# A change to a kernel

A Trainium2 kernel in Tile for eight cores. Each change is traced through the code before it is run; then its result is given, and at the end why.

## The inputs

From the reference program:

~~~python
D_MODEL = 1024
BATCH = 1
SEQ = 256
DEPTH = 1
MOBA_HEAD_DIM = 64
MOBA_HEADS = (D_MODEL // 2) // MOBA_HEAD_DIM
MOBA_WIDTH = MOBA_HEADS * MOBA_HEAD_DIM
MOBA_BLOCK = 256
MOBA_TOPK = 3
Q_BLOCK = 128
GLA_HEADS = 4
GLA_VAL_DIM = (D_MODEL // 2) // GLA_HEADS
GLA_KEY_DIM = GLA_VAL_DIM // 2
GLA_VWIDTH = GLA_HEADS * GLA_VAL_DIM
GLA_KWIDTH = GLA_HEADS * GLA_KEY_DIM
GLA_GATE_RANK = 16
GLA_GATE_TAU = 16.0
GLA_CHUNK = 64
MIX_WIDTH = MOBA_WIDTH + GLA_VWIDTH
IN_COLS = 3 * MOBA_WIDTH + 2 * GLA_KWIDTH + 2 * GLA_VWIDTH + GLA_GATE_RANK
D_FF = 256 * ((8 * D_MODEL // 3 + 255) // 256)
CONV_WIDTH = 3
ROPE_THETA = 10000.0
EPS = 1e-6
kernel_name = "hymba_moba_gla_convglu"
_drawn_inputs = setup_float32
def setup_float32(seed: int = 0) -> dict:
    key = jax.random.key(0)
    ks = jax.random.split(key, 16)
    f32 = jnp.float32
    D, L = D_MODEL, DEPTH
    nrm = lambda k, shape, fan: jax.random.normal(k, shape, f32) * (fan ** -0.5)
    return {
        "x": jax.random.normal(ks[0], (BATCH, SEQ, D), f32),
        "attn_norm_g": 1.0 + 0.02 * jax.random.normal(ks[1], (L, D), f32),
        "w_in": nrm(ks[2], (L, D, IN_COLS), D),
        "w_gate_up": nrm(ks[3], (L, GLA_GATE_RANK, GLA_KWIDTH), GLA_GATE_RANK),
        "b_gate": 0.1 * jax.random.normal(ks[4], (L, GLA_KWIDTH), f32),
        "gla_norm_g": 1.0 + 0.02 * jax.random.normal(ks[5], (L, GLA_HEADS, GLA_VAL_DIM), f32),
        "w_out": nrm(ks[6], (L, MIX_WIDTH, D), MIX_WIDTH),
        "ffn_norm_g": 1.0 + 0.02 * jax.random.normal(ks[7], (L, D), f32),
        "w_ffn_up": nrm(ks[8], (L, D, 2 * D_FF), D),
        "conv_w": nrm(ks[9], (L, CONV_WIDTH, 2 * D_FF), CONV_WIDTH),
        "conv_b": 0.02 * jax.random.normal(ks[10], (L, 2 * D_FF), f32),
        "w_ffn_down": nrm(ks[11], (L, D_FF, D), D_FF),
        "final_norm_g": 1.0 + 0.02 * jax.random.normal(ks[12], (D,), f32),
    }
def setup_float32(seed=0):
    import zlib
    import numpy as np
    out = dict(_drawn_inputs(seed))
    spreads = {}
    factors = {'attn_norm_g': 2.83,
     'b_gate': 3.184,
     'gla_norm_g': 6.462,
     'ffn_norm_g': 4.105,
     'conv_b': 4.192,
     'final_norm_g': 2.892}
    for name, (base, spread) in spreads.items():
        noise = np.random.default_rng([zlib.crc32(name.encode()), seed]).standard_normal(out[name].shape)
        drawn = base * np.exp(spread * noise) if base else spread * noise
        out[name] = __import__('jax').numpy.asarray(drawn.astype(out[name].dtype))
    for name, factor in factors.items():
        out[name] = (out[name] * factor).astype(out[name].dtype)
    return out
def setup_inputs():
    return {k: jnp.asarray(v).astype(jnp.bfloat16) for k, v in setup_float32(0).items()}
~~~

## The kernel

This version passes the check below.

~~~python
import contextlib
import numpy as np
import ml_dtypes
import concourse.bass as bass
from concourse import mybir
BF = mybir.dt.bfloat16
F32 = mybir.dt.float32
AF = mybir.ActivationFunctionType
OP = mybir.AluOpType
AX = mybir.AxisListType
RG = [list(range(8))]
S = 256
EPS = 1e-6
FT = [(0, 128), (128, 128), (256, 96)]
def input_shard_spec():
    ax = ("core_a", "core_b", "hbm")
    return {"w_out": (None, None, ax), "w_ffn_down": (None, ax, None)}
def _consts():
    bf = ml_dtypes.bfloat16
    p = np.arange(128)[:, None]
    n = np.arange(128)[None, :]
    dup = (p % 64 == n % 64).astype(np.float32)
    pos = np.arange(S, dtype=np.float64)[None, :]
    d = np.arange(128)[:, None] % 64
    inv = 1.0 / (10000.0 ** ((d % 32) / 32.0))
    ang = pos * inv
    cs = np.where(p < 64, np.cos(ang), np.where(d < 32, -np.sin(ang), np.sin(ang)))
    sel = [(4 * (p % 16) + q == np.arange(64)[None, :]).astype(np.float32) for q in range(4)]
    k = np.arange(64)
    blk = np.where(k[:, None] // 4 == k[None, :] // 4, 1.0 / 1024, 0.0).astype(np.float32)
    return (np.concatenate([dup, cs], 1).astype(bf),
            np.concatenate(sel, 1).astype(bf), blk)
def kernel(tc, ins, outs):
    nc = tc.nc
    dcs_np, sel_np, blk_np = _consts()
    dcs_d = nc.inline_tensor(dcs_np, name="c_dcs")
    sel_d = nc.inline_tensor(sel_np, name="c_sel")
    blk_d = nc.inline_tensor(blk_np, name="c_blk")
    pe, ve, ac, gp, sy = nc.tensor, nc.vector, nc.scalar, nc.gpsimd, nc.sync
    w_in = ins["w_in"][0].rearrange("(k p) c -> p k c", p=128)
    x_d = ins["x"][0]
    ET = mybir.EngineType
    with tc.sbuf_pool(name="sb", bufs=1) as P, tc.psum_pool(name="ps", bufs=1) as Q, \
            tc.manual_schedule(engines={ET.PE, ET.Activation, ET.DVE, ET.SP, ET.Pool}), contextlib.ExitStack() as stack:
        def sb(shape, dt, name):
            return P.tile(shape, dt, name=name)
        def ps(shape, dt, name, bank):
            return Q.tile(shape, dt, name=name, tag=f"b{bank}")
        xin = [sb([128, 1024], BF, f"x{i}") for i in range(2)]
        prm = sb([8, 128], BF, "prm")
        dcs = sb([128, 384], BF, "dcs")
        wA = sb([128, 8, 16], BF, "wA")
        wB = sb([128, 8, 2, 64], BF, "wB")
        wD = sb([128, 8, 2, 128], BF, "wD")
        wC = sb([128, 8, 4, 64], BF, "wC")
        gup = sb([17, 64], BF, "gup")
        gB = sb([128, 64], BF, "gB")
        sy.dma_start(out=xin[0][:], in_=x_d[0:128, :])
        pid = sy.partition_id()
        o64 = pid * 64
        hh = pid // 2
        oth = (hh * 4 + 1 - pid) * 64
        ac.dma_start(out=prm[:], in_=ins["attn_norm_g"][0].rearrange("(k p) -> k p", p=128))
        ac.dma_start(out=xin[1][:], in_=x_d[128:256, :])
        ac.preload_act_table_set("natural_log_exp_and_others")
        sy.dma_start(out=wA[:], in_=w_in[:, :, 3072:3088])
        sy.dma_start(out=wB[:, :, 0, :], in_=w_in[:, :, bass.ds(hh * 64 + 1536, 64)])
        sy.dma_start(out=wB[:, :, 1, :], in_=w_in[:, :, bass.ds(hh * 64 + 1792, 64)])
        sy.dma_start(out=gup[0:16, :], in_=ins["w_gate_up"][0][:, bass.ds(hh * 64, 64)])
        sy.dma_start(out=gup[16:17, :], in_=ins["b_gate"][:, bass.ds(hh * 64, 64)])
        sy.dma_start(out=wD[:, :, 1, 0:64], in_=w_in[:, :, bass.ds(o64 + 512, 64)])
        sy.dma_start(out=dcs[:], in_=dcs_d[:])
        sy.dma_start(out=wD[:, :, 0, 0:64], in_=w_in[:, :, bass.ds(o64, 64)])
        sy.dma_start(out=wC[:, :, 0, :], in_=w_in[:, :, bass.ds(o64 + 2560, 64)])
        sy.dma_start(out=wC[:, :, 1, :], in_=w_in[:, :, bass.ds(o64 + 2048, 64)])
        sy.dma_start(out=wC[:, :, 2, :], in_=w_in[:, :, bass.ds(oth + 2048, 64)])
        sy.dma_start(out=wC[:, :, 3, :], in_=w_in[:, :, bass.ds(o64 + 1024, 64)])
        gcol = sb([128, 1], BF, "gcol")
        sy.dma_start(out=gB[:], in_=ins["gla_norm_g"].rearrange("o h d -> o (h d)")[0, bass.ds(o64, 64)].partition_broadcast(128))
        wO = sb([128, 8, 128], BF, "wO")
        wo_d = ins["w_out"][0].rearrange("(s r q) d -> s q r d", s=2, q=64)
        for s in range(2):
            sy.dma_start(out=wO[s * 64:(s + 1) * 64], in_=wo_d[s])
        sy.dma_start(out=gcol[:], in_=ins["ffn_norm_g"].rearrange("o d -> d o")[bass.ds(pid * 128, 128), :])
        cvr = sb([8, 352], BF, "cvr")
        sy.dma_start(out=cvr[0:6, :], in_=ins["conv_w"][0].rearrange("j (h c) -> (j h) c", h=2)[:, bass.ds(pid * 352, 352)])
        sy.dma_start(out=cvr[6:8, :], in_=ins["conv_b"].rearrange("o (h c) -> (o h) c", h=2)[:, bass.ds(pid * 352, 352)])
        wU = [sb([128, 4, 2, 352], BF, f"wU{k}") for k in range(2)]
        wu_d = ins["w_ffn_up"][0].rearrange("(k p) (h c) -> p k h c", p=128, h=2)
        def load_up(k, h):
            sy.dma_start(out=wU[k][:, :, h, :], in_=wu_d[:, k * 4:k * 4 + 4, h, bass.ds(pid * 352, 352)])
        load_up(0, 0)
        load_up(0, 1)
        load_up(1, 0)
        load_up(1, 1)
        wF = sb([128, 3, 1024], BF, "wF")
        wf_d = ins["w_ffn_down"][0]
        sel = sb([128, 256], BF, "sel")
        blk = sb([64, 64], F32, "blk")
        fg = sb([64, 256], BF, "fg")
        dup, cs = dcs[:, 0:128], dcs[:, 128:384]
        one = sb([128, 128], BF, "one")
        ve.memset(one[:], 1.0)
        wrm = sb([128, 512], BF, "wrm")
        ve.memset(wrm[:], 0.0)
        eps = sb([128, 1], F32, "eps")
        ve.memset(eps[:], EPS)
        inv1k = sb([128, 1], BF, "inv1k")
        ve.memset(inv1k[:], 1.0 / 1024)
        lr = sb([17, 256], BF, "lr")
        ve.memset(lr[:], 1.0)
        c18 = sb([128, 192], BF, "c18")
        ve.memset(c18[:], 0.125)
        ident = sb([128, 128], BF, "ident")
        U = sb([128, 128], BF, "U")
        Bm = sb([128, 128], BF, "Bm")
        Dm = sb([128, 128], BF, "Dm")
        mneg = sb([128, 128], BF, "mneg")
        kh = sb([128, 4, 256], BF, "kh")
        msk = sb([128, 2, 192], BF, "msk")
        hs = [sb([128, 2, 258], BF, f"hs{t}") for t in range(3)]
        xz = [sb([128, 8, 16, 4], BF, f"xz{a}") for a in range(2)]
        xsl = sb([128, 2, 128], BF, "xsl")
        cR = sb([128, 256], F32, "cR")
        R = sb([128, 256], F32, "R")
        gp.affine_select(ident[:], one[:], [[1, 128]], OP.is_equal, 0.0, base=0, channel_multiplier=-1)
        gp.affine_select(U[:], one[:], [[1, 128]], OP.is_ge, 0.0, base=0, channel_multiplier=-1)
        gp.affine_select(Bm[:], one[:], [[32, 4], [0, 32]], OP.is_ge, 0.0, base=15, channel_multiplier=-1)
        gp.tensor_tensor(Dm[:], U[:], Bm[:], OP.subtract)
        gp.affine_select(mneg[:], wrm[:, 0:128], [[-1, 128]], OP.is_ge, 1e30, base=0, channel_multiplier=1)
        for h in range(4):
            ve.memset(kh[:, h], 0.0)
        gp.tensor_copy(wD[:, :, 1, 64:96], wD[:, :, 1, 32:64])
        gp.tensor_copy(wD[:, :, 1, 96:128], wD[:, :, 1, 0:32])
        gp.tensor_copy(wD[:, :, 0, 64:96], wD[:, :, 0, 32:64])
        gp.tensor_copy(wD[:, :, 0, 96:128], wD[:, :, 0, 0:32])
        for r in range(2):
            gp.affine_select(msk[:, r, 0:128], c18[:, 0:128], [[64, 4], [1, 32]], OP.is_ge, 0.0, base=32 * r,
                             channel_multiplier=-1)
            gp.affine_select(msk[:, r, 128:192], c18[:, 0:64], [[64, 2], [1, 32]], OP.is_ge, 0.0, base=32 * r,
                             channel_multiplier=-1)
        for t in range(3):
            gp.memset(hs[t][:, :, 0:2], 0.0)
        for a in range(2):
            gp.memset(xz[a][:], 0.0)
        def warm(n, bank):
            w = ps([128, 512], F32, f"wm{nc.next_id()}", bank)
            for _ in range(n):
                pe.matmul(w[:], lhsT=wrm[:, 0:128], rhs=wrm[:], start=True, stop=True)
        warm(4, 5)
        ss = sb([128, 2], F32, "ss")
        rs = sb([128, 2], F32, "rs")
        junk = sb([128, 1024], BF, "junk")
        xT = sb([128, 8, 256], BF, "xT")
        gat = sb([128, 8], F32, "gat")
        pg = ps([128, 8], BF, "pg", 7)
        pxT = [[ps([128, 4, 128], BF, f"pxT{i}{b}", ((0, 1), (3, 4))[i][b]) for b in range(2)] for i in range(2)]
        pxU = ps([128, 2, 128], BF, "pxU", 6)
        def tr(i, k):
            pe.transpose(pxU[:, k - 6, :] if i == 1 and k >= 6 else pxT[i][k // 4][:, k % 4, :], xin[i][:, k * 128:(k + 1) * 128], ident[:])
        def ev(i, b):
            ve.tensor_tensor(xT[:, 4 * b:4 * b + 4, i * 128:(i + 1) * 128], pxT[i][b][:],
                             gat[:, 4 * b:4 * b + 4].unsqueeze(2).to_broadcast([128, 4, 128]), OP.mult)
        pe.transpose(pg[:], prm[0:8, :], ident[0:8, 0:8])
        ve.tensor_copy(gat[:], pg[:])
        for i in range(2):
            for k in range(8):
                tr(i, k)
            ac.activation(junk[:], xin[i][:], AF.Square, accum_out=ss[:, i:i + 1])
        ev(0, 0)
        ev(0, 1)
        ev(1, 0)
        ve.tensor_tensor(xT[:, 4:6, 128:256], pxT[1][1][:, 0:2, :],
                         gat[:, 4:6].unsqueeze(2).to_broadcast([128, 2, 128]), OP.mult)
        def evk(k):
            ac.activation(xT[:, k, 128:256], pxU[:, k - 6, :], AF.Copy, scale=gat[:, k:k + 1])
        lms = sb([128, 2], F32, "lms")
        rs16 = sb([128, 2], BF, "rs16")
        nrs = sb([128, 2], F32, "nrs")
        ac.activation(lms[:], ss[:], AF.Ln, bias=eps[:], scale=1.0 / 1024)
        evk(6)
        ac.activation(rs16[:], lms[:], AF.Exp, scale=-0.5)
        evk(7)
        ac.activation(rs[:], lms[:], AF.Exp, scale=-0.5)
        R_p = ps([128, 256], F32, "R_p", 7)
        lz = ps([16, 256], F32, "lz", 2)
        def lzm(i, ks):
            for k in ks:
                pe.matmul(lz[:, i * 128:(i + 1) * 128], lhsT=wA[:, k, :], rhs=xT[:, k, i * 128:(i + 1) * 128],
                          start=(k == 0), stop=(k == 7))
        lzm(0, range(8))
        lzm(1, range(4))
        for i in range(2):
            pe.matmul(R_p[:, i * 128:(i + 1) * 128], lhsT=rs16[:, i:i + 1].to_broadcast([128, 128]), rhs=ident[:], start=True, stop=True)
        lzm(1, range(4, 8))
        ac.copy(R[:], R_p[:])
        ve.tensor_tensor(lr[0:16, :], lz[:], R[0:16, :], OP.mult)
        qk = [ps([128, 256], F32, f"qk{s}", (2, 4)[s]) for s in range(2)]
        def proj(s, ks):
            for k in ks:
                pe.matmul(qk[s][:], lhsT=wD[:, k, s, :], rhs=xT[:, k, :], start=(k == 0), stop=(k == 7))
        gqk = ps([128, 256], F32, "gqk", 3)
        def gproj(ks):
            for k in ks:
                pe.matmul(gqk[:], lhsT=wB[:, k].rearrange("p s c -> p (s c)"), rhs=xT[:, k, :], start=(k == 0), stop=(k == 7))
        za = sb([128, 2, 64], F32, "za")
        q2 = sb([128, 256], BF, "q2")
        k2 = sb([128, 256], BF, "k2")
        kr = sb([128, 256], BF, "kr")
        ls = sb([128, 2, 2, 64], BF, "ls")
        gqs = sb([128, 256], BF, "gqs")
        rf = sb([128, 4], F32, "rf")
        qx = sb([128, 256], BF, "qx")
        kx = sb([128, 4, 256], BF, "kx")
        qh = sb([128, 256], BF, "qh")
        mx = sb([128, 2], F32, "mx")
        sm = sb([128, 2], F32, "sm")
        pr = sb([128, 384], BF, "pr")
        vn = sb([128, 2, 192], BF, "vn")
        ex = sb([128, 2, 64], F32, "ex")
        gs = sb([128, 2, 64], F32, "gs")
        AT = sb([128, 6, 2, 32], BF, "AT")
        ATf = AT[:].rearrange("p j r t -> p (j r t)")
        osq = sb([128, 2, 128], BF, "osq")
        ors = sb([128, 2], F32, "ors")
        yn = sb([128, 2, 128], BF, "yn")
        yT = sb([128, 256], BF, "yT")
        pt = sb([128, 384], BF, "pt")
        hv = [slice(i * 128, (i + 1) * 128) for i in range(2)]
        Y = sb([128, 8, 256], BF, "Y")
        X1 = sb([128, 8, 256], BF, "X1")
        SSs = [sb([128, 8], F32, f"SS{i}") for i in range(2)]
        xr = sb([128, 8, 32], BF, "xr")
        drs = [sb([128, 1024], BF, f"drecv{a}") for a in range(2)]
        FGs = [sb([64, 8, 256], BF, f"FG{a}") for a in range(2)]
        cc = stack.enter_context(tc.collective(
            replica_groups=RG, shared_outs=[t[:] for t in (Y, X1, *SSs, xr, *drs, *FGs)], sems=16))
        gproj(range(5))
        zn = ps([128, 2, 64], F32, "zn", 7)
        for i in range(2):
            pe.matmul(zn[:, i, :], lhsT=lr[:, i * 128:(i + 1) * 128], rhs=gup[:], start=True, stop=True)
        gproj(range(5, 8))
        ve.tensor_tensor(cR[:], cs, R[:], OP.mult)
        ac.activation(za[:], zn[:], AF.Abs)
        ac.activation(za[:], za[:], AF.Exp, scale=-1.0)
        ac.activation(za[:], za[:], AF.Ln, bias=1.0)
        ve.tensor_tensor(gqs[:], gqk[:], R[:], OP.mult)
        ve.tensor_scalar(nrs[:], rs[:], -1.0, None, OP.mult)
        ve.tensor_scalar(lms[:], lms[:], -0.5, None, OP.mult)
        proj(1, range(5))
        gd = [ps([128, 256], F32, f"gd{s}", (0, 6)[s]) for s in range(2)]
        for s in (0, 1):
            hs_ = slice(64 * s, 64 * s + 64)
            pe.matmul(gd[s][:], lhsT=dup[hs_, :], rhs=gqs[hs_, :], start=True, stop=True)
        proj(1, range(5, 8))
        for i in range(2):
            ve.scalar_tensor_tensor(ls[:, i], zn[:, i].unsqueeze(1).to_broadcast([128, 2, 64]), 0.0,
                                    za[:, i].unsqueeze(1).to_broadcast([128, 2, 64]), OP.min, OP.subtract)
        ve.tensor_tensor(k2[:], qk[1][:], cR[:], OP.mult)
        G = ps([128, 2, 256], F32, "G", 1)
        l0, l1 = [ls[:, i].rearrange("p c d -> p (c d)") for i in range(2)]
        pe.matmul(G[:, 0, 0:128], lhsT=l0, rhs=U[:], start=True, stop=True)
        pe.matmul(G[:, 0, 128:256], lhsT=l0, rhs=one[:], start=True, stop=False)
        pe.matmul(G[:, 0, 128:256], lhsT=l1, rhs=U[:], start=False, stop=True)
        pe.matmul(G[:, 1, 0:128], lhsT=l0, rhs=Dm[:], start=True, stop=True)
        pe.matmul(G[:, 1, 128:256], lhsT=l1, rhs=Dm[:], start=True, stop=True)
        proj(0, range(4))
        kd = ps([128, 256], F32, "kd", 5)
        pe.matmul(kd[:], lhsT=dup, rhs=k2[:], start=True, stop=True)
        proj(0, range(4, 8))
        G4 = G[:, 0].rearrange("p (j r t) -> p j r t", j=4, r=2)
        for r in range(2):
            lo = slice(64 * r, 64 * r + 64)
            ac.activation(rf[lo, :], G4[lo, :, r, 15], AF.Copy, scale=1.0 / 16)
        ac.activation(qx[:], G[:, 1], AF.Exp, scale=1.0 / 16)
        def kexp(j):
            n = 64 * (j + 1)
            ac.activation(kx[:, j, 0:n], G[:, 0, 0:n], AF.Exp, bias=rf[:, j:j + 1], scale=-1.0 / 16)
        def khat(j):
            n = 64 * (j + 1)
            ve.tensor_tensor(kh[:, j, 0:n], gd[1][:, 0:n], kx[:, j, 0:n], OP.mult)
        sc = [ps([128, 128 * (i + 1)], F32, f"sc{i}", (4, 2)[i]) for i in range(2)]
        def smax(i):
            ve.tensor_reduce(mx[:, i:i + 1], sc[i][:], AX.X, OP.min)
        def sexp(i):
            ac.activation(pr[:, 128 * i:128 * (2 * i + 1)], sc[i][:], AF.Exp, bias=mx[:, i:i + 1], scale=-1.0,
                          accum_out=sm[:, i:i + 1])
        vr_p = [ps([128, 256], F32, f"vr_p{i}", (7, 0)[i]) for i in range(2)]
        def vproj(i, ks=range(8)):
            for k in ks:
                pe.matmul(vr_p[i][:], lhsT=xT[:, k, i * 128:(i + 1) * 128],
                          rhs=wC[:, k].rearrange("p s c -> p (s c)"), start=(k == 0), stop=(k == 7))
        pA = [ps([128, 192], F32, f"pA{r}", (3, 5)[r]) for r in range(2)]
        def gscore(jc):
            for j, c in jc:
                for r in range(2):
                    lo = slice(64 * r, 64 * r + 64)
                    b = 2 * j + r
                    pe.matmul(pA[r][:, c * 32:(c + 1) * 32], lhsT=kh[lo, j, 128 * (c // 4):128 * (c // 4) + 128],
                              rhs=qh[lo, b * 32:(b + 1) * 32], start=True, stop=True)
        def amask(c0, c1):
            for r in range(2):
                ve.tensor_tensor(AT[:, c0:c1, r, :], pA[r][:, c0 * 32:c1 * 32].rearrange("p (j t) -> p j t", t=32),
                                 msk[:, r, c0 * 32:c1 * 32].rearrange("p (j t) -> p j t", t=32), OP.mult)
        def gateexp(i):
            ac.activation(ex[:, i], vr_p[i][:, 0:64], AF.Exp, scale=nrs[:, i:i + 1])
        def gates(i):
            ve.tensor_tensor(gs[:, i], vr_p[i][:, 0:64], gB[:], OP.mult)
        def vals(i):
            ac.activation(vn[:, i], vr_p[i][:, 64:256], AF.Copy, scale=rs[:, i:i + 1])
        def gmul(i):
            gp.tensor_tensor(gs[:, i], gs[:, i], ex[:, i], OP.mult)
        oy = [ps([128, (192, 128)[i]], F32, f"oy{i}", (1, 7)[i]) for i in range(2)]
        def osquare(i):
            ac.activation(osq[:, i], oy[i][:, 0:128], AF.Square, accum_out=ors[:, i:i + 1])
        def ors_ln(i):
            ac.activation(ors[:, i:i + 1], ors[:, i:i + 1], AF.Ln, bias=eps[:], scale=1.0 / 128)
        def ors_exp(i):
            ac.activation(ors[:, i:i + 1], ors[:, i:i + 1], AF.Exp, bias=lms[:, i:i + 1], scale=-0.5)
        def gatelog(i):
            ac.activation(ex[:, i], ex[:, i], AF.Ln, bias=1.0)
        def gatesig(i):
            ac.activation(ex[:, i], ex[:, i], AF.Exp, scale=-1.0)
        def ynat(i):
            ve.scalar_tensor_tensor(yn[:, i, 64:128], oy[i][:, 0:64], ors[:, i:i + 1], gs[:, i], OP.mult, OP.mult)
        def ymoba(i):
            ve.tensor_scalar(yn[:, i, 0:64], oy[i][:, 128:192], sm[:, i:i + 1], None, OP.mult)
        kexp(0)
        kexp(1)
        ac.copy(kr[:], kd[:])
        ve.tensor_tensor(qh[:], gd[0][:], qx[:], OP.mult)
        khat(0)
        khat(1)
        ve.scalar_tensor_tensor(q2[:], qk[0][:], -0.125, cR[:], OP.mult, OP.mult)
        kexp(2)
        kexp(3)
        khat(2)
        vproj(0, range(4))
        gscore(((0, 0), (1, 1)))
        vproj(0, range(4, 8))
        amask(0, 2)
        khat(3)
        pe.matmul(sc[0][:], lhsT=ident[:], rhs=mneg[:], start=True, stop=False)
        pe.matmul(sc[0][:], lhsT=q2[:, 0:128], rhs=kr[:, 0:128], start=False, stop=True)
        pe.matmul(sc[1][:, 128:256], lhsT=ident[:], rhs=mneg[:], start=True, stop=False)
        pe.matmul(sc[1][:, 128:256], lhsT=q2[:, 128:256], rhs=kr[:, 128:256], start=False, stop=True)
        pe.matmul(sc[1][:, 0:128], lhsT=q2[:, 128:256], rhs=kr[:, 0:128], start=True, stop=True)
        gscore(((2, 2), (2, 4), (3, 3), (3, 5)))
        vals(0)
        gateexp(0)
        smax(0)
        smax(1)
        sexp(0)
        gatelog(0)
        vproj(1, range(2))
        pe.matmul(oy[0][:, 0:128], lhsT=ATf[:, 0:128], rhs=vn[:, 0, 0:128], start=True, stop=True)
        vproj(1, range(2, 4))
        pt_p = ps([128, 128], BF, "pt_p", 6)
        pt_q = ps([128, 256], BF, "pt_q", 4)
        pe.transpose(pt_p[:], pr[:, 0:128], ident[:])
        vproj(1, range(4, 8))
        osquare(0)
        amask(2, 6)
        gates(0)
        ve.tensor_copy(pt[:, 0:128], pt_p[:])
        ve.reciprocal(sm[:, 0:1], sm[:, 0:1])
        ors_ln(0)
        gatesig(0)
        ors_exp(0)
        ve.tensor_tensor(gs[:, 0], gs[:, 0], ex[:, 0], OP.mult)
        ac.activation(vn[:, 1, 0:128], vr_p[1][:, 64:192], AF.Copy, scale=rs[:, 1:2])
        sexp(1)
        gateexp(1)
        pe.matmul(oy[0][:, 128:192], lhsT=pt[:, 0:128], rhs=vn[:, 0, 128:192], start=True, stop=True)
        ymoba(0)
        ynat(0)
        ve.tensor_scalar(vn[:, 1, 128:192], vr_p[1][:, 192:256], rs[:, 1:2], None, OP.mult)
        pe.matmul(oy[1][:], lhsT=ATf[:, 128:256], rhs=vn[:, 0, 0:128], start=True, stop=False)
        pe.matmul(oy[1][:], lhsT=ATf[:, 256:384], rhs=vn[:, 1, 0:128], start=False, stop=True)
        yTp = ps([128, 256], BF, "yTp", 6)
        x1p = [ps([128, 128], F32, f"x1p{i}", (5, 3)[i]) for i in range(2)]
        gpid = gp.partition_id()
        for i in range(2):
            gp.tensor_copy(xsl[:, i, :], xin[i][:, bass.ds(gpid * 128, 128)])
        pe.transpose(yTp[:, hv[0]], yn[:, 0], ident[:])
        for b in (1, 2):
            pe.transpose(pt_q[:, (b - 1) * 128:b * 128], pr[:, b * 128:(b + 1) * 128], ident[:])
        ve.tensor_copy(yT[:, hv[0]], yTp[:, hv[0]])
        gates(1)
        ve.tensor_copy(pt[:, 128:384], pt_q[:])
        osquare(1)
        gatelog(1)
        ors_ln(1)
        gatesig(1)
        ors_exp(1)
        warm(1, 2)
        om1 = ps([128, 64], F32, "om1", 0)
        pe.matmul(om1[:], lhsT=pt[:, 128:256], rhs=vn[:, 0, 128:192], start=True, stop=False)
        pe.matmul(om1[:], lhsT=pt[:, 256:384], rhs=vn[:, 1, 128:192], start=False, stop=True)
        ve.reciprocal(sm[:, 1:2], sm[:, 1:2])
        ve.tensor_tensor(gs[:, 1], gs[:, 1], ex[:, 1], OP.mult)
        ac.activation(yn[:, 1, 0:64], om1[:], AF.Copy, scale=sm[:, 1:2])
        ynat(1)
        warm(2, 2)
        for i in range(2):
            pe.matmul(x1p[i][:], lhsT=xsl[:, i, :], rhs=ident[:], start=True, stop=False)
        pe.transpose(yTp[:, hv[1]], yn[:, 1], ident[:])
        ve.tensor_copy(yT[:, hv[1]], yTp[:, hv[1]])
        ac.preload_act_table_set("abs_reciprocal_sqrt_and_small")
        gcf = sb([128, 1], F32, "gcf")
        def send(i, out, in_, **kw):
            n = cc.remote_dma_broadcast_einops(out, in_, remote_sem=cc.sems[i], **kw)
            cc.wait_inc(cc.sems[i], n, acquire=[out])
        for i in range(2):
            send((0, 9)[i], Y[:, :, hv[i]], yT[:, hv[i]], repeat="R p f -> S p R f")
        ve.tensor_copy(gcf[:], gcol[:])
        x1g = sb([128, 256], BF, "x1g")
        sqs = sb([128, 256], BF, "sqs")
        x1o = sb([128, 256], BF, "x1o")
        ssp = ps([128, 2], F32, "ssp", 4)
        sso = [sb([128, 1], F32, f"sso{i}") for i in range(2)]
        def rowsq(i):
            pe.matmul(ssp[:, i:i + 1], lhsT=sqs[:, hv[i]], rhs=inv1k[:], start=True, stop=True)
            ve.tensor_copy(sso[i][:], ssp[:, i:i + 1])
        def outproj(i):
            for r in range(8):
                pe.matmul(x1p[i][:], lhsT=wO[:, r, :], rhs=Y[:, r, hv[i]], start=False, stop=(r == 7))
        def x1out(i):
            for b in range(2 - i):
                n = 128 // (2 - i)
                ve.tensor_scalar(x1g[:, i * 128 + b * n:i * 128 + (b + 1) * n], x1p[i][:, b * n:(b + 1) * n], gcf[:], None, OP.mult)
            ac.activation(sqs[:, hv[i]], x1p[i][:], AF.Square)
        outproj(0)
        x1out(0)
        cvT = sb([128, 3, 8], F32, "cvT")
        cvp = ps([128, 3, 8], BF, "cvp", 7)
        for t, (c0, cn) in enumerate(FT):
            pe.transpose(cvp[0:cn, t, :], cvr[:, c0:c0 + cn], ident[0:8, 0:8])
        ve.tensor_copy(cvT[:, 0:2, :], cvp[:, 0:2, :])
        ve.tensor_copy(cvT[0:96, 2, :], cvp[0:96, 2, :])
        def cv(t, j, h):
            cn = FT[t][1]
            return cvT[0:cn, t, j * 2 + h:j * 2 + h + 1]
        dg = [None] + [sb([FT[t][1], 2, 3, FT[t][1]], BF, f"dg{t}") for t in (1, 2)]
        def diag(t, j):
            cn = FT[t][1]
            ve.tensor_scalar(dg[t][:, 0, j, :], ident[0:cn, 0:cn], cv(t, j, 0), None, OP.mult)
        for j in range(3):
            diag(1, j)
        warm(2, 0)
        outproj(1)
        rowsq(0)
        x1out(1)
        for i in range(2):
            ac.copy(x1o[:, hv[i]], x1p[i][:])
        for i, sl in ((1, slice(0, 64)), (10, slice(64, 128)), (3, None), (2, hv[1])):
            if sl is None:
                send(i, SSs[0][:].unsqueeze(2), sso[0][:], repeat="R p f -> S p R f")
            else:
                send(i, X1[:, :, sl], x1g[:, sl], repeat="R p f -> S p R f")
        hT = [sb([128, 256], BF, f"hT{t}") for t in range(3)]
        hps = [[ps([128, 2, 128], F32, f"hp{t}{b}", (t, 6 - t)[b]) for b in range(2)] for t in range(2)]
        hp2 = [ps([128, 256], F32, f"hp2{h}", (2, 0)[h]) for h in range(2)]
        def hreg(t, h, lo, n):
            cn = FT[t][1]
            return hp2[h][0:cn, lo:lo + n] if t == 2 else hps[t][lo // 128][:, h, lo % 128:lo % 128 + n]
        def up(t, lo, n, hs_=(0, 1), ks=range(8)):
            c0, cn = FT[t]
            for h in hs_:
                for k in ks:
                    pe.matmul(hreg(t, h, lo, n), lhsT=wU[k // 4][:, k % 4, h, c0:c0 + cn], rhs=X1[:, k, lo:lo + n],
                              start=(k == 0), stop=(k == 7))
        up(0, 0, 64)
        up(0, 64, 64)
        tot = [sb([128, 1], F32, f"tot{i}") for i in range(2)]
        def rsum(i):
            ve.tensor_reduce(tot[i][:], SSs[i][:], AX.X, OP.add)
        rsum(0)
        rowsq(1)
        send(12, SSs[1][:].unsqueeze(2), sso[1][:], repeat="R p f -> S p R f")
        send(4, xr[:], x1o[:], rearrange="R d (S t) -> S d R t", sizes=dict(t=32))
        for a in range(2):
            for q in range(4):
                gp.tensor_copy(xz[a][:, 2 * q:2 * q + 2, :, q], xr[:, 2 * q:2 * q + 2, 16 * a:16 * a + 16])
        ve.memset(wF[0:1, :, 0:1], 0.0)
        for h in range(2):
            for j in range(3):
                ve.tensor_scalar(dg[2][:, h, j, :], ident[0:96, 0:96], cv(2, j, h), None, OP.mult)
        for t, (c0, cn) in enumerate(FT):
            sy.dma_start(out=wF[0:cn, t, :], in_=wf_d[c0:c0 + cn, :])
        sy.dma_start(out=sel[:], in_=sel_d[:])
        sy.dma_start(out=blk[:], in_=blk_d[:])
        sy.dma_start(out=fg[:], in_=ins["final_norm_g"].rearrange("(q j) -> q j", q=4).partition_broadcast(16))
        tot16 = [sb([128, 1], BF, f"tot16{i}") for i in range(2)]
        rbp = ps([128, 256], F32, "rbp", 7)
        rb = sb([128, 256], F32, "rb")
        def rstd(i):
            ac.activation(tot16[i][:], tot[i][:], AF.Abs_reciprocal_sqrt, bias=eps[:])
        def rbc(i):
            pe.matmul(rbp[:, hv[i]], lhsT=tot16[i][:].to_broadcast([128, 128]), rhs=ident[:], start=True, stop=True)
            ve.tensor_copy(rb[:, hv[i]], rbp[:, hv[i]])
        def scale(t, hs_, lo, n):
            cn = FT[t][1]
            if t == 2:
                ve.tensor_tensor(hs[t][0:cn, hs_, 2:258], hreg(t, hs_, 0, 256), rb[0:cn, :], OP.mult)
                return
            ve.tensor_tensor(hs[t][0:cn, hs_, 2 + lo:2 + lo + n], hreg(t, hs_, lo, n),
                             rb[0:cn, lo:lo + n].unsqueeze(1).to_broadcast([cn, 2, n]), OP.mult)
        gts = [sb([128, 256], BF, f"gt{t}") for t in range(3)]
        def silu(t, g, vbias):
            cn = FT[t][1]
            ac.activation(gts[t][0:cn, :], g, AF.Silu, bias=cv(t, 3, 0) if vbias else 0.0)
        def gate(t, v):
            cn = FT[t][1]
            v4, g4 = [y.rearrange("p (s a t) -> p s a t", a=2, t=16) for y in (v, gts[t][0:cn, :])]
            o4 = hT[t][0:cn, :].rearrange("p (a s t) -> p s a t", a=2, t=16)
            if t < 2:
                ve.tensor_tensor(o4, v4, g4, OP.mult)
            else:
                for a in range(2):
                    ve.scalar_tensor_tensor(o4[:, :, a, :], v4[:, :, a, :], cv(t, 3, 1), g4[:, :, a, :], OP.add, OP.mult)
        both = slice(0, 2)
        rstd(0)
        up(1, 0, 128, (0,))
        up(1, 0, 128, (1,), range(6))
        rbc(0)
        up(1, 0, 128, (1,), range(6, 8))
        rsum(1)
        rstd(1)
        scale(0, both, 0, 128)
        ac.preload_act_table_set("silu_and_others")
        up(0, 128, 128, (0,))
        up(0, 128, 128, (1,))
        scale(1, both, 0, 128)
        rbc(1)
        scale(0, both, 128, 128)
        up(1, 128, 128)
        up(2, 0, 256)
        cg = sb([128, 256], BF, "cg")
        cw = [sb([128, 3, 256], BF, f"cw{t}") for t in range(2)]
        def taps(t, js=(2, 1, 0)):
            for j in js:
                if j == 2:
                    ac.activation(cw[t][:, j, :], hs[t][:, 1, j:j + 256], AF.Identity, bias=cv(t, 3, 1), scale=cv(t, j, 1))
                else:
                    ac.activation(cw[t][:, j, :], hs[t][:, 1, j:j + 256], AF.Copy, scale=cv(t, j, 1))
        def tapsum(t, js=(1, 0)):
            for j in js:
                ve.tensor_tensor(cw[t][:, 2, :], cw[t][:, 2, :], cw[t][:, j, :], OP.add)
        ve.tensor_scalar(cg[:], hs[0][:, 0, 2:258], cv(0, 2, 0), cv(0, 3, 0), OP.mult, OP.add)
        ve.scalar_tensor_tensor(cg[:], hs[0][:, 0, 1:257], cv(0, 1, 0), cg[:], OP.mult, OP.add)
        scale(1, both, 128, 128)
        ve.scalar_tensor_tensor(cg[:], hs[0][:, 0, 0:256], cv(0, 0, 0), cg[:], OP.mult, OP.add)
        taps(0)
        taps(1, (2,))
        silu(0, cg[:], False)
        taps(1, (1, 0))
        tapsum(0, (1,))
        scale(2, 0, 0, 256)
        tapsum(0, (0,))
        gate(0, cw[0][:, 2, :])
        scale(2, 1, 0, 256)
        hc1 = ps([128, 256], F32, "hc1", 7)
        hc2 = [ps([96, 256], F32, f"hc2{h}", 1 + h) for h in range(2)]
        def conv_pe(t, hs_):
            for h in hs_:
                for j in range(3):
                    pe.matmul((hc1 if t == 1 else hc2[h])[:], lhsT=dg[t][:, h, j, :], rhs=hs[t][0:FT[t][1], h, j:j + 256], start=(j == 0), stop=(j == 2))
        dps = [[ps([128, 512], F32, f"dp{a}{h}", ((3, 4), (5, 6))[a][h]) for h in range(2)] for a in range(2)]
        def down(t, a, hs_=(0, 1)):
            cn = FT[t][1]
            for h in hs_:
                pe.matmul(dps[a][h][:], lhsT=hT[t][0:cn, a * 128:(a + 1) * 128], rhs=wF[0:cn, t, h * 512:(h + 1) * 512],
                          start=(t == 0), stop=(t == 2))
        conv_pe(1, (0,))
        conv_pe(2, (0,))
        down(0, 0)
        conv_pe(2, (1,))
        down(0, 1)
        tapsum(1)
        silu(1, hc1[:], True)
        gate(1, cw[1][:, 2, :])
        silu(2, hc2[0][:], True)
        ac.preload_act_table_set("abs_reciprocal_sqrt_and_small")
        gate(2, hc2[1][:])
        for t, a, h in ((1, 0, 0), (1, 0, 1), (2, 0, 0), (2, 0, 1), (1, 1, 0), (2, 1, 0), (1, 1, 1), (2, 1, 1)):
            down(t, a, (h,))
        fin = [ps([64, 256], F32, f"fin{a}", 1 + a) for a in range(2)]
        def resid(a, rs_):
            for r in rs_:
                pe.matmul(fin[a][:, (r % 2) * 128:(r % 2) * 128 + 128], lhsT=xz[a][:, r].rearrange("p t q -> p (t q)"),
                          rhs=ident[:], start=(r == 0), stop=False)
        resid(0, range(8))
        od = outs[0][0].rearrange("(s a t) (q j) -> a (t q) s j", s=8, a=2, q=4)
        for a in range(2):
            ds_ = sb([128, 1024], BF, f"dsend{a}")
            ve.tensor_copy(ds_[:, 0:512], dps[a][0][:])
            ac.copy(ds_[:, 512:1024], dps[a][1][:])
            for h in (slice(0, 512), slice(512, 1024)):
                send(((5, 14), (6, 13))[a][h.start // 512], drs[a][:, h], ds_[:, h], rearrange="R (S t) d -> S (R t) d", sizes=dict(t=16))
        fs = [sb([64, 1], F32, f"fs{a}") for a in range(2)]
        fr = [sb([64, 1], F32, f"fr{a}") for a in range(2)]
        ft = [ps([64, 1], F32, f"ft{a}", (7, 0)[a]) for a in range(2)]
        fj = [sb([64, 256], BF, f"fj{a}") for a in range(2)]
        fo = [sb([64, 256], BF, f"fo{a}") for a in range(2)]
        fw = [sb([64, 256], BF, f"fw{a}") for a in range(2)]
        def fsum(a, qs):
            for q in qs:
                pe.matmul(fin[a][:], lhsT=sel[:, q * 64:(q + 1) * 64], rhs=drs[a][:, q * 256:(q + 1) * 256], start=False, stop=(q == 3))
        def fsq(a):
            ac.activation(fj[a][:], fin[a][:], AF.Square, accum_out=fs[a][:])
        def fmean(a):
            pe.matmul(ft[a][:], lhsT=blk[:], rhs=fs[a][:], start=True, stop=True)
        def frstd(a):
            ac.activation(fr[a][:], ft[a][:], AF.Abs_reciprocal_sqrt, bias=eps[0:64])
        fsum(0, range(2))
        resid(1, range(2))
        fsum(0, range(2, 4))
        fsq(0)
        ve.tensor_tensor(fw[0][:], fin[0][:], fg[:], OP.mult)
        resid(1, range(2, 8))
        fsum(1, range(2))
        fmean(0)
        fsum(1, range(2, 4))
        frstd(0)
        ve.tensor_scalar(fo[0][:], fw[0][:], fr[0][:], None, OP.mult)
        fsq(1)
        ve.tensor_tensor(fw[1][:], fin[1][:], fg[:], OP.mult)
        fmean(1)
        frstd(1)
        ve.tensor_scalar(fo[1][:], fw[1][:], fr[1][:], None, OP.mult)
        for a, i, p0, p1, q in ((0, 7, 0, 32, sy), (0, 15, 32, 64, ac), (1, 8, 0, 32, sy), (1, 11, 32, 64, ac)):
            send(i, FGs[a][p0:p1], fo[a][p0:p1], repeat="R p f -> S p R f")
            q.dma_start(out=od[a, p0:p1], in_=FGs[a][p0:p1])
~~~

## The check

Each version is built for the chip and then run in the instruction-level simulator with its race detector on. The run must end, and the outputs must be finite and agree with the reference within bounds. A version can fail by a data race, a semaphore race, a deadlock, NaN or inf, wrong values, a read of memory that it has not written, or a refusal by the build. The simulator fills memory that was never written with NaN and refuses most reads of bytes that still belong to an earlier tile. Tile gives a tile its slot at its first write; tiles of one tag take their slots in the order in which the code first writes them, while other ready work may be reordered; a deadlock over slots is found when the kernel is built. The race detector takes semaphore waits and drains, with what follows from them, as order. Queue order serves between TensorE's matmuls and transposes, except in the row-tile case below; on another engine it does not order a compute instruction's write after an earlier compute instruction's read, whatever the distance. It also counts as data races, when nothing orders them, two engines on one PSUM bank and 32-partition quadrant, reads included; two matmuls from different row tiles of one tiling mode into one bank and quadrant; and two Pool instructions in which different Q7 cores both read or both write the same 16 partitions, the cores being counted from each operand's start partition. A wait on an engine's compute instruction covers its earlier compute instructions. Most reads of SBUF or PSUM bytes last written under another tensor's name are refused, padding included.

## Change 1, to the kernel above

~~~diff
--- before.py
+++ after.py
@@ -234,7 +234,7 @@
         drs = [sb([128, 1024], BF, f"drecv{a}") for a in range(2)]
         FGs = [sb([64, 8, 256], BF, f"FG{a}") for a in range(2)]
         cc = stack.enter_context(tc.collective(
-            replica_groups=RG, shared_outs=[t[:] for t in (Y, X1, *SSs, xr, *drs, *FGs)], sems=16))
+            replica_groups=RG, shared_outs=[t[:] for t in (Y, X1, *SSs, xr, *drs, *FGs)], sems=18))
         gproj(range(5))
         zn = ps([128, 2, 64], F32, "zn", 7)
         for i in range(2):
@@ -374,21 +374,22 @@
         pe.matmul(oy[0][:, 128:192], lhsT=pt[:, 0:128], rhs=vn[:, 0, 128:192], start=True, stop=True)
         ymoba(0)
         ynat(0)
-        ve.tensor_scalar(vn[:, 1, 128:192], vr_p[1][:, 192:256], rs[:, 1:2], None, OP.mult)
         pe.matmul(oy[1][:], lhsT=ATf[:, 128:256], rhs=vn[:, 0, 0:128], start=True, stop=False)
         pe.matmul(oy[1][:], lhsT=ATf[:, 256:384], rhs=vn[:, 1, 0:128], start=False, stop=True)
         yTp = ps([128, 256], BF, "yTp", 6)
-        x1p = [ps([128, 128], F32, f"x1p{i}", (5, 3)[i]) for i in range(2)]
+        qv = [slice(q * 64, (q + 1) * 64) for q in range(4)]
+        x1p = [ps([128, 64], F32, f"x1p{q}", (5, 1, 3, 0)[q]) for q in range(4)]
         gpid = gp.partition_id()
         for i in range(2):
             gp.tensor_copy(xsl[:, i, :], xin[i][:, bass.ds(gpid * 128, 128)])
         pe.transpose(yTp[:, hv[0]], yn[:, 0], ident[:])
         for b in (1, 2):
             pe.transpose(pt_q[:, (b - 1) * 128:b * 128], pr[:, b * 128:(b + 1) * 128], ident[:])
+        osquare(1)
         ve.tensor_copy(yT[:, hv[0]], yTp[:, hv[0]])
         gates(1)
         ve.tensor_copy(pt[:, 128:384], pt_q[:])
-        osquare(1)
+        ve.tensor_scalar(vn[:, 1, 128:192], vr_p[1][:, 192:256], rs[:, 1:2], None, OP.mult)
         gatelog(1)
         ors_ln(1)
         gatesig(1)
@@ -402,8 +403,8 @@
         ac.activation(yn[:, 1, 0:64], om1[:], AF.Copy, scale=sm[:, 1:2])
         ynat(1)
         warm(2, 2)
-        for i in range(2):
-            pe.matmul(x1p[i][:], lhsT=xsl[:, i, :], rhs=ident[:], start=True, stop=False)
+        for q in range(4):
+            pe.matmul(x1p[q][:], lhsT=xsl[:, q // 2, :], rhs=ident[:, qv[q % 2]], start=True, stop=False)
         pe.transpose(yTp[:, hv[1]], yn[:, 1], ident[:])
         ve.tensor_copy(yT[:, hv[1]], yTp[:, hv[1]])
         ac.preload_act_table_set("abs_reciprocal_sqrt_and_small")
@@ -411,8 +412,8 @@
         def send(i, out, in_, **kw):
             n = cc.remote_dma_broadcast_einops(out, in_, remote_sem=cc.sems[i], **kw)
             cc.wait_inc(cc.sems[i], n, acquire=[out])
-        for i in range(2):
-            send((0, 9)[i], Y[:, :, hv[i]], yT[:, hv[i]], repeat="R p f -> S p R f")
+        for q in range(4):
+            send((0, 9, 16, 17)[q], Y[:, :, qv[q]], yT[:, qv[q]], repeat="R p f -> S p R f")
         ve.tensor_copy(gcf[:], gcol[:])
         x1g = sb([128, 256], BF, "x1g")
         sqs = sb([128, 256], BF, "sqs")
@@ -422,16 +423,17 @@
         def rowsq(i):
             pe.matmul(ssp[:, i:i + 1], lhsT=sqs[:, hv[i]], rhs=inv1k[:], start=True, stop=True)
             ve.tensor_copy(sso[i][:], ssp[:, i:i + 1])
-        def outproj(i):
+        def outproj(q):
             for r in range(8):
-                pe.matmul(x1p[i][:], lhsT=wO[:, r, :], rhs=Y[:, r, hv[i]], start=False, stop=(r == 7))
-        def x1out(i):
-            for b in range(2 - i):
-                n = 128 // (2 - i)
-                ve.tensor_scalar(x1g[:, i * 128 + b * n:i * 128 + (b + 1) * n], x1p[i][:, b * n:(b + 1) * n], gcf[:], None, OP.mult)
-            ac.activation(sqs[:, hv[i]], x1p[i][:], AF.Square)
-        outproj(0)
-        x1out(0)
+                pe.matmul(x1p[q][:], lhsT=wO[:, r, :], rhs=Y[:, r, qv[q]], start=False, stop=(r == 7))
+        def x1out(q):
+            ve.tensor_scalar(x1g[:, qv[q]], x1p[q][:], gcf[:], None, OP.mult)
+            ac.activation(sqs[:, qv[q]], x1p[q][:], AF.Square)
+        def x1own(q):
+            ac.copy(x1o[:, qv[q]], x1p[q][:])
+        for q in range(2):
+            outproj(q)
+            x1out(q)
         cvT = sb([128, 3, 8], F32, "cvT")
         cvp = ps([128, 3, 8], BF, "cvp", 7)
         for t, (c0, cn) in enumerate(FT):
@@ -447,12 +449,16 @@
             ve.tensor_scalar(dg[t][:, 0, j, :], ident[0:cn, 0:cn], cv(t, j, 0), None, OP.mult)
         for j in range(3):
             diag(1, j)
-        warm(2, 0)
-        outproj(1)
+        warm(2, 2)
+        outproj(2)
+        x1out(2)
+        x1own(0)
+        x1own(1)
+        outproj(3)
         rowsq(0)
-        x1out(1)
-        for i in range(2):
-            ac.copy(x1o[:, hv[i]], x1p[i][:])
+        x1out(3)
+        x1own(2)
+        x1own(3)
         for i, sl in ((1, slice(0, 64)), (10, slice(64, 128)), (3, None), (2, hv[1])):
             if sl is None:
                 send(i, SSs[0][:].unsqueeze(2), sso[0][:], repeat="R p f -> S p R f")
~~~

### Trace

1. Hunks in order.
- `sems=16` becomes `sems=18` on the collective.
- The DVE write of `vn[:, 1, 128:192]` from `vr_p[1]` (bank 0) moves to after the `pt[:, 128:384]` copy. `osquare(1)` moves above the `yT` copy. `x1p` becomes four `[128, 64]` F32 tiles in banks 5, 1, 3, 0. `qv` is a new name.
- The opening matmuls into `x1p` become four, with `rhs=ident[:, qv[q % 2]]`.
- The `Y` sends become four, on semaphores 0, 9, 16, 17.
- `outproj`, `x1out` and a new `x1own` go by quarter.
- `warm(2, 0)` becomes `warm(2, 2)`, and the second half is reordered by quarter.

2. Semaphore indices. Listed from the sends: 0, 9, 16, 17 for `Y`; 1, 10, 3, 2 for `X1` and `SSs[0]`; 12 for `SSs[1]`; 4 for `xr`; 5, 14, 6, 13 for `drs`; 7, 15, 8, 11 for `FGs`. That is 18 distinct values, 0 to 17, so `cc.sems[17]` exists. No semaphore carries two transfers, so no wait can be met by a different send's increments. The overview page of the Trainium skill gives 256 semaphores per core. How many the collective may take is not printed; two more is a small growth.

3. Moved `vn` write. Is `vn[:, 1, 128:192]` read before it is written? `oy[1]` reads `vn[:, 0, 0:128]` and `vn[:, 1, 0:128]`, which are other bytes, written by `vals(0)` and the ACT copy. The only reader is the second `om1` matmul, `rhs=vn[:, 1, 128:192]`, which stands after the write's new place in the code. The dependency is therefore write then read, and `om1` orders it.

4. Does that move trap bank 0? The readers of `vr_p[1]` are the ACT copy, `gateexp(1)`, `gates(1)` and now the moved `tensor_scalar`. All stand before `pe.matmul(om1[:], ..., start=True`, the first write of the next bank 0 tile. The moved instruction on DVE follows the `pt` copy, which needs only the PE transposes into `pt_q`, and these come before `om1` on PE. Those transposes need `pr[:, 128:384]` from `sexp(1)`, already issued. No cycle arises.

5. `osquare(1)`. Between its old and new place there are only DVE instructions, so the ACT order remains `gateexp(1)`, `osquare(1)`, `gatelog(1)`. It reads `oy[1][:, 0:128]`, complete after the `stop=True` matmul above it. `ynat(1)`, the DVE reader of the same bank, comes after in program order and also needs `ors`, which comes through `osquare(1)`. No collision.

6. Bank 0 and `x1p[3]`. `x1p[3]` is created before `om1` is created, with the same tag `b0`. Does that give it the slot first? A slot goes by first write. `om1` is first written after `warm(1, 2)`; `x1p[3]` is first written in the loop after the following `warm(2, 2)`. So the order is `vr_p[1]`, `om1`, `x1p[3]`, then `hps[0][0]`.
`om1`'s only reader is `ac.activation(yn[:, 1, 0:64], om1[:], ...)`, which needs the DVE reciprocal of `sm[:, 1:2]` and nothing later on PE. So PE waits for that read and then writes `x1p[3]`. The next transpose needs `yn[:, 1]`, which depends on the same ACT read and on `ynat(1)`, neither of which waits for `x1p`. Closed.

7. The other three banks.
- Bank 5: `kd`, `pA[1]`, `x1p[0]`, then `hps[1][1]`. The last `pA[1]` read is `amask(2, 6)`, earlier.
- Bank 1: `G`, `oy[0]`, `x1p[1]`, then `hps[1][0]` and `hc2[0]`. The readers of `oy[0]` are `osquare(0)`, `ymoba(0)` and `ynat(0)`, all earlier. The final reader of `x1p[1]` is `x1own(1)`, before `up(1, 0, 128, (0,))`.
- Bank 3: `gqk`, `pA[0]`, `x1p[2]`, then `dps[0][0]`. Last reader `x1own(2)`, earlier.
- Bank 0 after the change: `x1own(3)` precedes `up(0, 0, 64)`, the first write of `hps[0][0]`.
All successions close.

8. `warm(2, 2)` in the second half. With the old target, a warm tile in bank 0 would have been first written before `outproj(3)` while `x1p[3]` still held the slot. The diff moves it to bank 2. Bank 2 succession: `lz`, `qk[0]`, `sc[1]`, the warm tiles, then `hp2[0]`. `sc[1]` is last read by `sexp(1)`, whose results are needed well before. Closed by `warm(2, 2)`.

9. Accumulation groups. Each `x1p[q]` group opens with `start=True` and stays open until `outproj(q)` with `stop=(r == 7)`. The PSUM page of the Trainium skill says that a `first_mm` clears the bits of the whole bank over the quadrants written. What PE writes in between: `yTp` bank 6, `cvp` bank 7, warm bank 2, `ssp` bank 4. None falls in 5, 1, 3 or 0, and the four groups are in four banks. No bits are cleared under an open group.

10. Values of the opening matmul. q=0: `lhsT=xsl[:, 0, :]`, `rhs=ident[:, 0:64]` gives tokens 0..63 by feature. q=1: `ident[:, 64:128]` gives tokens 64..127. q=3: `xsl[:, 1, :]` with `ident[:, 64:128]` gives tokens 192..255. `qv[3]` is `slice(192, 256)`. The residual matches `Y[:, r, qv[q]]`. Contraction is 128, M is 128, N is 64: legal, 256 bytes of one bank.

11. Sends. q=0: `yT[:, 0:64]` to `Y[:, :, 0:64]`; q=2: `yT[:, 128:192]`. The four slices cover 0..255 once. The form equals the existing `X1[:, :, slice(0, 64)]` send with `x1g[:, 0:64]`. `yT` is written by two copies, `hv[0]` and `hv[1]`, both above the loop, and is not rewritten. `outproj(q)` reads exactly what `acquire=[out]` of send q covers. Could waits between sends block all cores? Every core issues the same order, and no send of `Y` depends on a received `Y` quarter, so each wait is fed.

12. Quarter readers. `x1out(q)` writes `x1g[:, qv[q]]` on DVE and `sqs[:, qv[q]]` on ACT, both from one bank. The two engines would collide if unordered, but they touch the same tile, and Tile serializes two engines on one bank within a tensor. The later `x1own(q)` is on ACT, after `x1out(q)`.
`rowsq(0)` reads `sqs[:, 0:128]`, written by `x1out(0)` and `x1out(1)`, both earlier. `rowsq(1)` reads 128..255, written by `x1out(2)` and `x1out(3)`, above it. Send 2 takes `x1g[:, hv[1]]`, complete after `x1out(3)`. Send 4 takes `x1o[:]`, four quarters written by `x1own(0..3)`. `cvp` in bank 7 still follows `oy[1]`, last read by `ynat(1)`.

13. Names. `x1o` is allocated before `x1own` is called; `hv` stays for the halves; loop variable `q` clashes with no closure, since the functions take it as a parameter. SBUF does not grow.

14. Weighing. No fault has been found. The riskiest new access is the first write of `x1p[3]` in bank 0 behind `om1`; the line that closes it is the ACT read `ac.activation(yn[:, 1, 0:64], om1[:], ...)`, standing before the loop and dependent on nothing after it. What remains unseen is the collective's handling of 18 semaphores. The forecast is a pass.

Verdict before the run: it passes the check (chance of passing: 90 in 100).

### Result

The version passed the check.

## Why change 1 passed

A near version deadlocked:

~~~text
concourse.bass_interp.DeadlockException: Deadlock detected!
Tile wm532_533 (needed by I-534, InstMatmult from kernel.py::149) is waiting for a slot of tag 'b0' of pool 'ps' (bufs=1); all of that tag's slots are held by x1p3_446.
If the tiles on a line above must be live at the same time, raise bufs= for their tag or give some of them another tag.
Core 0, ins I-535, InstMatmult from kernel.py::149 deadlocked waiting for instruction I-534, InstMatmult from kernel.py::149 to start in instruction I-535
Core 0, ins I-536, InstMatmult from kernel.py::428 deadlocked waiting for instruction I-535, InstMatmult from kernel.py::149 to start in instruction I-536
[cut]
~~~

From that version to this one:

~~~diff
--- before.py
+++ after.py
@@ -450,5 +450,5 @@
         for j in range(3):
             diag(1, j)
-        warm(2, 0)
+        warm(2, 2)
         outproj(2)
         x1out(2)
~~~

Quarter 3 of `x1p` now lives in bank 0: `x1p = [ps([128, 64], F32, f"x1p{q}", (5, 1, 3, 0)[q]) for q in range(4)]`, and tag `b0` has one slot. `x1p[3]` takes it at its opening matmul (`start=True, stop=False`) and keeps it until `outproj(3)`, `x1out(3)` and `x1own(3)` are done. Any other `b0` tile first written in between must wait, while PE issues in code order under `manual_schedule`. The line that keeps this right is `warm(2, 2)`: bank 2's last real tenant, `sc[1]`, was last read by `sexp(1)`, long before.

The near version differs only there. With `warm(2, 0)`, `wm532_533`, needed by I-534, waits for `b0`, "held by x1p3_446". I-535 waits for I-534, and I-536 for I-535; I-536 is likely the first matmul of `outproj(2)`. `outproj(3)`, whose readers would free the slot, stands behind them, so the cycle cannot open. The rule, one slot per tag until the holder's last access, comes from the code's `bufs=1` and the message. Before the change `warm(2, 0)` was safe: `x1p` used banks 5 and 3, and the `b0` holder `om1` had already been read.

At the other end, `om1` is read by the ACT copy into `yn[:, 1, 0:64]`, which needs nothing behind `x1p[3]`'s first write.

On a chip. No chip run of this version is shown, and a pass in the simulator leaves that open.

The trace in hindsight. The forecast was right. Step 8 decided it: it named the bank 0 warm tile written "before `outproj(3)` while `x1p[3]` still held the slot", which the near run's message confirms. Step 6 closed the other end, `om1` before `x1p[3]`.

Step 9 is false in one item: "What PE writes in between: ... `ssp` bank 4". `rowsq(0)` stands after `outproj(3)`, the last group to close; the conclusion stands.

Step 11 asks whether "waits between sends" could block. `cc.wait_inc` by default executes nothing and holds no engine; later accesses to the acquired buffers wait.

The recount of semaphores gives 18, 0 to 17. Step 2 left open how many the collective may take; the pass settles that the build accepts 18.

To carry over. When an accumulator is moved into another single-slot PSUM tag, list every tile first written under that tag between the accumulator's first write and its last read, scratch warm-up tiles included, and check that none precedes on PE the matmuls the release depends on.
